# A change to a kernel

A Trainium2 kernel in raw Bass. Each change is traced through the code before it is run; then its result is given, and at the end why.

## The inputs

From the reference program:

~~~python
D_MODEL = 1024
BATCH = 1
SEQ = 256
DEPTH = 2
CHUNK = 64
N_A = DEPTH // 2
N_B = DEPTH - N_A
RET_HEADS = 4
RET_DK = D_MODEL // RET_HEADS
RET_DV = 2 * RET_DK
RET_V = RET_HEADS * RET_DV
MLA_HEADS = 8
QK_NOPE = 128
QK_ROPE = 64
V_HEAD = 128
Q_LORA = 256
KV_LORA = 128
Q_BLOCK = 128
N_EXPERTS = 16
N_GROUPS = 4
EXPERTS_PER_GROUP = N_EXPERTS // N_GROUPS
TOP_K = 2
D_EXPERT = 512
ROPE_THETA = 10000.0
EPS = 1e-6
kernel_name = "yoco_retention_mla_grouped_moe"
_drawn_inputs = setup_inputs
def setup_inputs(seed: int = 0) -> dict:
    key = jax.random.key(seed)
    ks = jax.random.split(key, 32)
    f32 = jnp.float32
    D = D_MODEL
    def nrm(k, shape, fan_in, mult=1.0):
        return jax.random.normal(k, shape, f32) * (mult * fan_in ** -0.5)
    def gain(k, shape):
        return 1.0 + 0.02 * jax.random.normal(k, shape, f32)
    offset = jax.random.randint(ks[2], (BATCH, 1), 0, 4096, dtype=jnp.int32)
    positions = offset + jnp.arange(SEQ, dtype=jnp.int32)[None, :]
    return {
        "x": jax.random.normal(ks[0], (BATCH, SEQ, D), f32),
        "c": jax.random.normal(ks[1], (BATCH, D), f32),
        "positions": positions,
        "w_mod": nrm(ks[3], (DEPTH, D, 6 * D), D, 0.5),
        "b_mod": 0.02 * jax.random.normal(ks[4], (DEPTH, 6 * D), f32),
        "norm_mix": gain(ks[5], (DEPTH, D)),
        "norm_ffn": gain(ks[6], (DEPTH, D)),
        "ret_w_in": nrm(ks[7], (N_A, D, 2 * D + 2 * RET_V), D),
        "ret_w_out": nrm(ks[8], (N_A, RET_V, D), RET_V),
        "w_mod_kv": nrm(ks[9], (D, 2 * D), D, 0.5),
        "b_mod_kv": 0.02 * jax.random.normal(ks[10], (2 * D,), f32),
        "norm_kv": gain(ks[11], (D,)),
        "mla_w_kv_a": nrm(ks[12], (D, KV_LORA + QK_ROPE), D),
        "mla_kv_norm": gain(ks[13], (KV_LORA,)),
        "mla_w_kv_b": nrm(ks[14], (KV_LORA, MLA_HEADS * (QK_NOPE + V_HEAD)), KV_LORA),
        "mla_w_q_a": nrm(ks[15], (N_B, D, Q_LORA), D),
        "mla_q_norm": gain(ks[16], (N_B, Q_LORA)),
        "mla_w_q_b": nrm(ks[17], (N_B, Q_LORA, MLA_HEADS * (QK_NOPE + QK_ROPE)), Q_LORA),
        "mla_w_o": nrm(ks[18], (N_B, MLA_HEADS * V_HEAD, D), MLA_HEADS * V_HEAD),
        "router_w": nrm(ks[19], (D, N_EXPERTS), D),
        "router_b": 0.01 * jax.random.normal(ks[20], (N_EXPERTS,), f32),
        "moe_w_gate": nrm(ks[21], (DEPTH, N_EXPERTS, D, D_EXPERT), D),
        "moe_w_up": nrm(ks[22], (DEPTH, N_EXPERTS, D, D_EXPERT), D),
        "moe_w_down": nrm(ks[23], (DEPTH, N_EXPERTS, D_EXPERT, D), D_EXPERT),
        "final_norm": gain(ks[24], (D,)),
    }
def setup_inputs(seed=0):
    import zlib
    import numpy as np
    out = dict(_drawn_inputs(seed))
    spreads = {}
    factors = {'b_mod_kv': 4.69,
     'norm_kv': 8.0,
     'mla_kv_norm': 8.0,
     'mla_q_norm': 8.0,
     'final_norm': 2.86}
    for name, (base, spread) in spreads.items():
        noise = np.random.default_rng([zlib.crc32(name.encode()), seed]).standard_normal(out[name].shape)
        drawn = base * np.exp(spread * noise) if base else spread * noise
        out[name] = __import__('jax').numpy.asarray(drawn.astype(out[name].dtype))
    for name, factor in factors.items():
        out[name] = (out[name] * factor).astype(out[name].dtype)
    return out
~~~

## The kernel

This version passes the check below. Parts that the changes do not touch are left out, as marked.

~~~python
from contextlib import ExitStack
import numpy as np
import concourse.bass as bass
from concourse import mybir
F32 = mybir.dt.float32
I32 = mybir.dt.int32
ALU = mybir.AluOpType
ACT = mybir.ActivationFunctionType
AX = mybir.AxisListType
P = 128
D = 1024
KT = D // P
SEQ = 256
# ... lines 14 to 16 left out
MH, NOPE, ROPE, VH = 8, 128, 64, 128
HALF = ROPE // 2
QL, KVL = 256, 128
NE, NG, EG = 16, 4, 4
DE = 512
PAIRS = NE // 2
SLOTS = 64
ROUNDS = SEQ // SLOTS
ASSIGNED = 2 * SEQ
MOST_ROUNDS = 15
CH = 64
SOFT = float(NOPE + ROPE) ** -0.5
# ... lines 29 to 36 left out
C_ROW = C_SUM4 + NE
# ... lines 38 to 44 left out
def constants():
# ... lines 46 to 60 left out
    c[:, C_FREQ + 1] = np.tile(10000.0 ** (-i[:HALF] / HALF), P // HALF)
# ... lines 62 to 75 left out
ROW_OF = {v: (g, r) for g, pair in enumerate(ROW_PAIRS) for r, v in enumerate(pair)}
# ... lines 77 to 89 left out
STREAM = [("mod", 0), ("mod", 1), ("win", 0), ("win", 1), ("win", 2), ("mod", 2), ("mod", 3)]
# ... lines 91 to 101 left out
        STREAM += [("mod", m) for m in range(FIRST_MOD, _m)]
assert _m == LATE_MOD
STREAM += [("wout", i) for i in range(4)]
# ... lines 105 to 110 stand in the diff
OUTSIDE = sum(BUFFERS[0][m % len(BUFFERS[0])] != IN_RING for m in range(6 * PAIRS))
ARENA = 12544
MLA_AT = N_RET + 6 * PAIRS - OUTSIDE
MLA_ITEMS = [("kva", 0), ("qa", 0), ("mod", LATE_MOD), ("mod", LATE_MOD + 1), ("kvb", 0), ("qb", 0)]
# ... lines 115 to 117 left out
AT = {item: i for i, item in enumerate(STREAM)}
AT.update({item: MLA_AT + i for i, item in enumerate(MLA_ITEMS)})
# ... lines 120 to 132 left out
def build_kernel(nc, t, out):
    with ExitStack() as ctx:
# ... lines 135 to 141 left out
        xe = sb("xe", [P, KT * ASSIGNED + SLOTS])
        xnT = xe[:, 0:KT * SEQ].rearrange("p (k s) -> p k s", k=KT)
# ... lines 144 to 166 left out
        extra = xe[:, KT * SEQ:2 * KT * SEQ]
# ... lines 168 to 200 left out
        at = [0]
        def take(n):
            at[0] += n
            assert at[0] <= ARENA, at[0]
            return arena[:, at[0] - n:at[0]]
        trig, decay = take(1024), take(1024)
        early_free = arena[:, 0:2048]
        pick_all = trig.rearrange("p (t s) -> p t s", t=TT)
        trig = trig.rearrange("p (w f s) -> p w f s", w=2, f=2)
        kept = at[0]
        columns = decay[:, 0:ASSIGNED]
        spare = ARENA - 6144
        outside = [[arena[:, spare:spare + 2048], arena[:, spare + 2048:spare + 4096]],
                   [arena[:, spare + 4096:spare + 6144], acc[:].rearrange("p t d -> p (t d)")],
                   [extra, xnT.rearrange("p k s -> p (k s)")],
# ... lines 216 to 218 left out
        yT_late = take(2048).rearrange("p (k s) -> p k s", s=SEQ)
        inner = take(384)
        prod = take(1024).rearrange("p (f s) -> p f s", f=2)
        at[0] = spare
        qT = take(2048).rearrange("p (k s) -> p k s", s=SEQ)
        kT = take(2048).rearrange("p (k s) -> p k s", s=SEQ)
        vh = take(2048).rearrange("p (b t n) -> p b t n", b=2, t=TT)
# ... lines 226 to 234 left out
        at[0] = kept
        xgT = take(1024).rearrange("p (k s) -> p k s", s=P)
        sil = take(DE)
        hid = take(DE)
        hid_flat = take(DE)
        hidT = hid_flat.rearrange("p (k s) -> p k s", s=P)
        yg = take(D)
        parts = sil[:, 0:SEQ]
        pick = take(256).rearrange("p (t s) -> p t s", t=TT)
        pick_last = take(256).rearrange("p (t s) -> p t s", t=TT)
        pickT = take(256).rearrange("p (t s) -> p t s", t=TT)
        assert at[0] <= spare
        at[0] = kept
        hnT = take(2048).rearrange("p (k s) -> p k s", s=SEQ)
        oT = hnT
        small = take(14)
# ... lines 251 to 253 left out
        knT = take(2048).rearrange("p (k s) -> p k s", s=SEQ)
        vm = take(2048).rearrange("p (t n) -> p t n", t=TT)
# ... lines 256 to 263 stand in the diff
        prob, probT = y[:, :, 0:384], y[:, :, 384:768]
        bank = [ctx.enter_context(nc.psum_tensor(f"bank{i}", [P, 512], F32)) for i in range(8)]
        mla_bank = bank[4:] + bank[:4]
# ... lines 267 to 272 left out
        firsts = [extra.rearrange("p (t d) -> p t d", t=TT), y[:]]
        def tok(tt):
            return slice(tt * P, (tt + 1) * P)
# ... lines 276 to 279 left out
            else:
                half = outside[b - RING + (2 if l and b - RING >= 2 else 0)][f]
            return half.rearrange("p (k n) -> p k n", k=(4 if m % 6 < 4 else 2))
# ... lines 283 to 289 stand in the diff
        gains_in, gcol_copied = sem("gains_in"), sem("gcol_copied")
        x_in = [sem(f"x_in{i}") for i in range(TT)]
        small_in, pos_in, cst_in, gb_in, fn_in, router_in = (
# ... lines 293 to 318 left out
        rope_w, kr_copied = sem("rope_w"), sem("kr_copied")
        ck_raw, kr_raw, lat_sq, lat_ms, lat_root, lat_norm, lat_turned, ckT_ready, qaT_ready = (
            sem(n) for n in ("ck_raw", "kr_raw", "lat_sq", "lat_ms", "lat_root", "lat_norm",
                             "lat_turned", "ckT_ready", "qaT_ready"))
        kv_done, lat_act, lat_dve, qb_done, kr_mult, kr_ready, qr_ready = (
            sem(n) for n in ("kv_done", "lat_act", "lat_dve", "qb_done", "kr_mult",
                             "kr_ready", "qr_ready"))
# ... lines 326 to 332 left out
        S = {n: sem(n) for n in MOE}
# ... lines 334 to 336 left out
        def out_block(i, a, n):
            w = slot(AT[("wout", i)]).rearrange("p (k n) -> p k n", k=4)
            return w[:, 2 * a:2 * a + 2, n * 512:(n + 1) * 512]
        def out_rows(i, tt, a):
            return yTs[i // 2][:, 4 * (i % 2) + 2 * a:4 * (i % 2) + 2 * a + 2, tok(tt)]
        def row_sums(i):
            return gate[:, 2 + i % 2, :].rearrange("p (i k s) -> p i k s", i=4, k=2)
        w_first, w_fourth = (extra[:, 1024 * i:1024 * i + 1024].rearrange("p (k n) -> p k n", k=2) for i in range(2))
        class Count:
            def __init__(self, s):
                self.s, self.n = s, 0
            def step(self, eng, ins):
                self.n += 1
                ins.then_inc(self.s, 1)
                eng.wait_ge(self.s, self.n)
        block = ctx.enter_context(nc.Block())
        @block.sync
        def _(sp):
            def source(kind, n):
# ... lines 356 to 367 left out
                if kind == "kva":
                    return t["mla_w_kv_a"].rearrange("(p k) n -> p k n", p=P)
                if kind == "qa":
                    return t["mla_w_q_a"][0].rearrange("(p k) n -> p k n", p=P)
                if kind == "kvb":
                    return t["mla_w_kv_b"].rearrange("(k p) n -> p k n", p=P)
                if kind == "qb":
# ... lines 375 to 377 left out
            def load(i, src, halves=(0, 1)):
                if len(src.shape) == 4:
                    dst = slot(i).rearrange("p (a k n) -> p a k n", a=2, k=2)
# ... lines 381 to 384 left out
                dst = slot(i)[:, 0:k * n].rearrange("p (k n) -> p k n", k=k)
                for f in halves:
                    ks, ns = slice(0, k), slice(f * n // 2, (f + 1) * n // 2)
                    if k > 1:
                        ks, ns = slice(f * k // 2, (f + 1) * k // 2), slice(0, n)
                    sp.dma_start(dst[:, ks, ns], src[:, ks, ns]).then_inc(landed[f][i % RING], 16)
            def matrix(l, pair, j):
                w = t[("moe_w_gate", "moe_w_up", "moe_w_down")[j // 2]][l]
                w = w[bass.ds(pair * 2 + j % 2, 1)]
                if j < 4:
                    return w.rearrange("e (p k) n -> p (e k) n", p=P)
                return w.rearrange("e (a p k) n -> p (e a) k n", p=P, a=2)
# ... lines 397 to 403 stand in the diff
                sp.wait_ge(s, v)
            sp.dma_start(rows[0:1, :], t["c"]).then_inc(small_in, 16)
            sp.dma_start(rows[1:13, :], t["b_mod"].rearrange("l (r c) -> (l r) c", c=D)).then_inc(small_in, 16)
            for tt in range(TT):
                sp.dma_start(h[:, tt, :], t["x"][0, tok(tt), :]).then_inc(x_in[tt], 16)
            def first(kind, n, halves=(0, 1)):
                load(AT[(kind, n)], source(kind, n), halves)
            first("mod", 0)
            first("mod", 1)
            first("win", 0, (0,))
            first("win", 1, (0,))
            first("mod", 2)
            released(0)
            first("mod", 3)
            first("win", 2, (0,))
            for r in range(EARLY):
                first("win", r, (1,))
            for i in range(AT[("win", EARLY)], N_RET):
# ... lines 422 to 424 left out
            for l in range(2):
# ... lines 426 to 431 left out
                def outside_down():
                    if l == 0:
                        sp.wait_ge(o_done, 2 * RH)
                    else:
                        sp.wait_ge(att_o, MH)
# ... lines 437 to 477 left out
                def begun_behind(pair):
                    if len(ended) == pair:
                        ended.append(sp.value_load(bounds[l][0:1, pair + 1:pair + 2], min_val=pair + 1, max_val=ROUNDS * PAIRS * (l + 1)))
                    return ended[pair]
# ... lines 482 to 501 left out
            for tt in range(TT):
                sp.wait_ge(h_ready, 8 + tt + 1)
                sp.dma_start(out[0, tok(tt), :], acc[:, tt, :]).then_inc(stored, 16)
            sp.wait_ge(stored, 16 * TT)
        @block.tensor
        def _(pe):
            def arrived(i, extra=None, halves=(0, 1)):
                v = 16 * (i // RING + 1)
                for f in halves:
                    pe.wait_ge(landed[f][i % RING], v if extra is None else extra * 16 + v)
# ... lines 512 to 541 left out
            def mod_parts_of(m):
                i = AT[("mod", m)]
                w = slot(i).rearrange("p (k n) -> p k n", k=KT)
# ... lines 545 to 562 left out
            def row_sum(v, b):
                pe.wait_ge(mod_sum, 2 * v + 2)
                at = C_ROW + P - 1 - ROW_OF[v][1]
# ... lines 566 to 641 left out
            for r in range(EARLY, 12):
# ... lines 643 to 646 left out
                pair = (bank[0], bank[1]) if r % 2 == 0 else (bank[2], bank[3])
# ... lines 648 to 712 left out
            for i in range(OUT_BLOCKS):
                pe.wait_ge(yT_copied, 2 * i + 2)
                first, end = i == 0, i == OUT_BLOCKS - 1
# ... lines 716 to 724 left out
            for i in range(OUT_BLOCKS):
                first, end = i == 0, i == OUT_BLOCKS - 1
# ... lines 727 to 744 left out
            def experts(l):
                n = 1 + 2 * l
                begin0 = pe.value_load(bounds[0][0:1, PAIRS:PAIRS + 1], min_val=PAIRS, max_val=ROUNDS * PAIRS) if l else 0
                def turn_h(tt, f):
                    for j in range(4):
                        k = 4 * f + j
                        at = bank[(5, 6, 7, 4)[2 * tt + f]][:, j * P:(j + 1) * P]
                        if tt == 1 and f == 1 and j >= 2:
                            at = bank[6][:, (j - 2) * P:(j - 1) * P]
# ... lines 754 to 814 left out
                second = pe.value_load(bounds[l][0:1, 1:2], min_val=1, max_val=ROUNDS * PAIRS * (l + 1))
# ... lines 816 to 819 left out
                def rounds(pair, begin, end, here, w, last=False):
                    chosen_slots = pick_last if last else pick
                    with pe.Fori(begin, end) as u:
                        pe.wait_ge(S["picked"], u + pair + (PAIRS - 1) * l + (0 if last else 1))
# ... lines 824 to 840 left out
                        for tt in range(TT):
                            ins = pe.matmul(info_bank[:, SEQ:SEQ + 4], chosen_slots[:, tt, :], table[:, tt, :, bass.ds(pair * 2, 2)],
# ... lines 843 to 931 left out
                def bound(at, least):
                    return pe.value_load(bounds[l][0:1, at], min_val=least, max_val=ROUNDS * PAIRS * (l + 1))
                begin, end = begin0, second
                for pair in range(PAIRS):
                    if pair:
                        begin, end = end, bound(slice(pair + 1, pair + 2), pair + 1)
                    if pair == PAIRS - 1:
                        pe.wait_ge(picked_last, 3 * l + 3)
                    rounds(pair, begin, end, lambda j, f: landed_in(6 * pair + j, f), lambda j, k: weight(6 * pair + j, k), last=(pair == PAIRS - 1))
# ... lines 941 to 943 left out
            def item(name, k):
                i = AT[(name, 0)]
                arrived(i)
                return slot(i)
            kva = item("kva", 0)[:, 0:KT * 192].rearrange("p (k n) -> p k n", k=KT)
            pe.wait_ge(xn_dve, 8)
            pe.wait_ge(xn_act, 8)
            for tt in range(TT):
                for k in range(KT):
                    ins = pe.matmul(mla_bank[4][:, tt * 192:(tt + 1) * 192], hnT[:, k, tok(tt)], kva[:, k, :],
                                    start=(k == 0), stop=(k == KT - 1))
            ins.then_inc(ck_raw, 1)
            qa = item("qa", 0)[:, 0:KT * QL].rearrange("p (k n) -> p k n", k=KT)
            pe.wait_ge(xn_dve, 12)
            pe.wait_ge(xn_act, 12)
            for tt in range(TT):
                for k in range(KT):
                    ins = pe.matmul(mla_bank[6][:, tt * QL:(tt + 1) * QL], xnT[:, k, tok(tt)], qa[:, k, :],
# ... lines 962 to 965 left out
                for f in range(2):
                    for at in range(TT):
                        ins = pe.transpose(mla_bank[5][:, f * SEQ + at * P:f * SEQ + (at + 1) * P],
                                           kr_s[:, at, f].rearrange("p c n -> p (c n)"), ident)
                ins.then_inc(kr_raw, 1)
            ins.then_inc(kr_raw, 1)
            pe.wait_ge(mod_sum, LATE_MOD + 2)
            pe.wait_ge(kr_mult, 2)
# ... lines 974 to 976 left out
            for tt in range(TT):
                ins = pe.transpose(mla_bank[7][:, tok(tt)], cn[:, tt, :], ident)
            ins.then_inc(lat_turned, 1)
# ... lines 980 to 983 left out
            ins.then_inc(lat_turned, 1)
            kvb = item("kvb", 0)[:, 0:2048].rearrange("p (h n) -> p h n", h=MH)
            pe.wait_ge(ckT_ready, 1)
            for b in range(4):
                if b == 2:
                    pe.wait_ge(mod_stored, MOD_STORED[(10, 1)])
                for j in range(2):
                    ins = pe.matmul(mla_bank[1 + b][:, j * SEQ:(j + 1) * SEQ], kvb[:, 2 * b + j, 0:NOPE], ckT, start=True, stop=True)
                ins.then_inc(kv_done, 1)
            pe.wait_ge(kr_mult, 2)
            pe.wait_ge(qaT_ready, 2)
            for tt in range(TT):
                for n in range(2):
                    b = (5, 6, 7, 0)[2 * tt + n]
                    ins = pe.matmul(mla_bank[b][:], ckT[:, tok(tt)], kvb[:, 4 * n:4 * n + 4, NOPE:NOPE + VH], start=True, stop=True)
                    ins.then_inc(kv_done, 1)
# ... lines 1000 to 1011 stand in the diff
                if b % 2 == 0:
                    pe.wait_ge(lat_act, b // 2 + 1)
                else:
                    pe.wait_ge(lat_dve, b // 2 + 1)
                for j in range(2):
                    for k in range(2):
                        ins = pe.matmul(mla_bank[1 + b][:, j * SEQ:(j + 1) * SEQ], qb[:, k, 2 * b + j, 0:NOPE], qaT[:, k, :],
                                        start=(k == 0), stop=(k == 1))
                ins.then_inc(qb_done, 1)
            def scores(hd):
                b = att_bank[hd % 3]
                if hd >= 3:
                    pe.wait_ge(att_exp, 2 * (hd - 2))
                for tt in range(TT):
# ... lines 1026 to 1034 stand in the diff
                pe.wait_ge(att_prob, 2 * (hd + 1))
                if hd >= 2:
                    pe.wait_ge(probT_ready, hd - 1)
                for j in range(3):
                    ins = pe.transpose(b[:, tok(j)], prob[:, hd % 2, tok(j)], ident)
# ... lines 1040 to 1049 left out
            pe.wait_ge(kr_mult, 6)
            pe.wait_ge(lat_act, 6)
            pe.wait_ge(lat_dve, 6)
            pe.wait_ge(qr_ready, 2)
            pe.wait_ge(kr_ready, 5)
            scores(0)
            scores(1)
            for hd in range(MH):
                if hd + 2 < MH:
# ... lines 1059 to 1062 left out
            attend(MH - 1)
            pe.wait_ge(att_exp, 2 * MH)
            pe.wait_ge(oT_ready, MH)
            for i in range(2):
                w = item(f"wo{i}", 0).rearrange("p (k n) -> p k n", k=4)
                for tt in range(TT):
                    for n in range(2):
                        for kk in range(4):
                            ins = pe.matmul(mla_bank[(5, 7, 0, 4)[2 * tt + n]][:], oT[:, 4 * i + kk, tok(tt)],
# ... lines 1072 to 1087 left out
        def _(act):
# ... lines 1089 to 1093 left out
            act.dma_start(late[4:5, :], t["norm_kv"].unsqueeze(0)).then_inc(gains_in, 16)
            act.dma_start(gains[0:1, :], t["mla_kv_norm"].rearrange("(r c) -> r c", c=P)).then_inc(gains_in, 16)
            act.dma_start(gains[1:3, :], t["mla_q_norm"].rearrange("l (r c) -> (l r) c", c=P)).then_inc(gains_in, 16)
            def late_loads():
                act.dma_start(cst[:, C_TRI:C_DECAY], t["constants"][:, C_TRI:C_DECAY]).then_inc(router_in, 16)
                act.dma_start(decay, t["constants"][:, C_DECAY:C_COLUMN]).then_inc(router_in, 16)
                act.wait_ge(cpad_cleared, 2)
                act.dma_start(wr[:, :, 0:NE], t["router_w"].rearrange("(k p) n -> p k n", p=P)).then_inc(router_in, 16)
                act.dma_start(br[:], t["router_b"].unsqueeze(0).to_broadcast([P, NE])).then_inc(router_in, 16)
                gate_bias(0)
            def gate_bias(l):
                for i, g in enumerate((2, 5)):
                    act.dma_start(gate[:, 2 * l + i, :], t["b_mod"][l:l + 1, g * D:(g + 1) * D].to_broadcast([P, D])).then_inc(gb_in, 16)
# ... lines 1107 to 1114 left out
            def squares_behind(l):
                total = act.value_load(bounds[l][0:1, PAIRS:PAIRS + 1], min_val=PAIRS, max_val=ROUNDS * PAIRS * (l + 1))
                for i in range(4):
                    n2, tt = i // 2, i % 2
                    c = slice(n2 * 512, (n2 + 1) * 512)
# ... lines 1120 to 1153 left out
            def modulate_half(f):
# ... lines 1155 to 1157 left out
                for k in (4 * f + 2, 4 * f + 3):
                    A(xnT[:, k, :], xnT[:, k, :], ACT.Identity, bias=modc[:, k:k + 1],
                      scale=scale[:, 0, k:k + 1]).then_inc(xn_act, 1)
            for b in (1, 3):
                act.wait_ge(y_turned, b + 1)
                A(xnT[:, 2 * b:2 * b + 2, :].rearrange("p k s -> p (k s)"), bank[b][:], ACT.Copy).then_inc(raw_act, 1)
            modulate_half(0)
            act.dma_start(posi, t["positions"].to_broadcast([P, SEQ])).then_inc(pos_in, 16)
            modulate_half(1)
            act.wait_ge(angles_ready, 2)
            A(trig[:, :, 1, :], rem, ACT.Sin).then_inc(trig_ready, 1)
            A(trig[:, :, 0, :], crem, ACT.Sin).then_inc(trig_ready, 1)
# ... lines 1170 to 1201 left out
            def experts(l):
# ... lines 1203 to 1206 left out
                def copy_turned(b, q):
                    act.wait_ge(h_turned, 4 * l + q + 1)
                    A(xnT[:, 4 * (q % 2):4 * (q % 2) + 4, tok(q // 2)], bank[b][:].rearrange("p (k s) -> p k s", k=4), ACT.Copy).then_inc(ht_act, 1)
# ... lines 1210 to 1226 left out
                A(xnT[:, 6:8, tok(1)], bank[6][:, 0:2 * P].rearrange("p (k s) -> p k s", k=2), ACT.Copy).then_inc(ht_act, 1)
# ... lines 1228 to 1233 left out
                def out_all(first):
                    for k in range(1, KT, 2):
                        act.wait_ge(S["gathered"], first * 2 + k + 1)
                        A(xe[:, k * ASSIGNED:(k + 1) * ASSIGNED], bank[(0, 5, 3, 6)[k % 4]][:], ACT.Identity,
                          bias=modc[:, MOD_COL[l] + 24 + k:MOD_COL[l] + 25 + k],
                          scale=scale[:, 1 + 2 * l, k:k + 1]).then_inc(S["xg_act"], 1)
                def round_of(u, last):
                    info_bank = bank[5 if l else 6]
                    if l == 0:
                        act.wait_ge(S["gathered"], u * 2 + 2)
                        for j in range(4):
                            k = 4 + j
                            ins = A(xgT[:, k, :], bank[5][:, tok(j)], ACT.Identity,
# ... lines 1247 to 1254 left out
                    for e in range(2):
                        r = slice(e * 64, (e + 1) * 64)
# ... lines 1257 to 1279 left out
            modulate(2, xnT, 2, MOD_COL[1])
            act.wait_ge(ck_raw, 1)
            for tt in range(TT):
                raw = mla_bank[4][:, tt * 192 + KVL:(tt + 1) * 192].rearrange("p (f n) -> p f n", f=2)
                A(kr_s[:, tt], raw.unsqueeze(2).to_broadcast([P, 2, 4, HALF]), ACT.Copy).then_inc(kr_copied, 1)
            for tt in range(TT):
                A(cn[:, tt, :], mla_bank[4][:, tt * 192:tt * 192 + KVL], ACT.Square, accum_out=msq[:, tt:tt + 1]).then_inc(lat_sq, 1)
            for tt in range(TT):
                act.wait_ge(kr_raw, 2)
# ... lines 1289 to 1291 left out
            act.wait_ge(lat_turned, 1)
            A(ckT, mla_bank[7][:, 0:SEQ], ACT.Copy, scale=lat_gain[:, 0:1]).then_inc(ckT_ready, 1)
            act.wait_ge(rope_w, 1)
            for b in (1, 3):
                act.wait_ge(kv_done, b)
                A(knT[:, 2 * (b - 1):2 * b, :], mla_bank[b][:].rearrange("p (k s) -> p k s", k=2), ACT.Copy).then_inc(lat_act, 1)
            for b in (0, 2):
# ... lines 1299 to 1305 stand in the diff
                if hd >= 2:
                    act.wait_ge(prob_turned, hd - 1)
                b = att_bank[hd % 3]
                for tt in range(TT):
                    s = slice(0, P) if tt == 0 else slice(P, P + SEQ)
# ... lines 1311 to 1321 left out
            for hd in range(MH):
                if hd + 1 < MH:
# ... lines 1324 to 1327 left out
            act.dma_start(gate[:, 0, :], t["final_norm"].unsqueeze(0).to_broadcast([P, D])).then_inc(fn_in, 16)
            head_out(MH - 1)
# ... lines 1330 to 1335 left out
        def _(dve):
            own = Count(dstep)
            def inverse_rms(n, tt):
                one = slice(tt, tt + 1)
# ... lines 1340 to 1368 left out
            own.step(dve, dve.memset(xe[:, KT * ASSIGNED:KT * ASSIGNED + SLOTS], 0.0))
# ... lines 1370 to 1374 left out
            for f in range(2):
                dve.wait_ge(y_turned, 2 * f + 1)
                dve.tensor_copy(xnT[:, 4 * f:4 * f + 2, :].rearrange("p k s -> p (k s)"), bank[2 * f][:]).then_inc(raw_dve, 1)
# ... lines 1378 to 1381 left out
            scale_steps = Count(scales_ready)
# ... lines 1383 to 1391 left out
            def first_scales(f):
                k = slice(4 * f, 4 * f + 4)
# ... lines 1394 to 1396 left out
            def modulate_half(f):
                dve.wait_ge(mod_stored, 2 * f + 2)
                dve.wait_ge(raw_dve, f + 1)
                for k in (4 * f, 4 * f + 1):
                    dve.tensor_scalar(xnT[:, k, :], xnT[:, k, :], scale[:, 0, k:k + 1], modc[:, k:k + 1],
                                      ALU.mult, ALU.add).then_inc(xn_dve, 1)
            def first_sums():
                for m in (2, 3):
                    i = AT[("mod", m)]
                    w = slot(i).rearrange("p (k n) -> p k n", k=KT)
# ... lines 1407 to 1428 left out
            steps = Count(mod_step)
# ... lines 1430 to 1436 left out
            own.step(dve, dve.tensor_scalar(turns, turns, nearest, None, ALU.subtract))
            first = 6.28125
            second = float(np.float32(round((2 * np.pi - first) * 2 ** 22) / 2 ** 22))
            third = float(2 * np.pi - first - second)
            own.step(dve, dve.scalar_tensor_tensor(rem, turns, -first, ang, ALU.mult, ALU.add))
            own.step(dve, dve.scalar_tensor_tensor(rem, turns, -second, rem, ALU.mult, ALU.add))
# ... lines 1443 to 1447 left out
            def mod_main(m, ks=(0, 1, 2, 3)):
                v, half = divmod(m, 2)
                i = AT[("mod", m)]
                w = slot(i).rearrange("p (k n) -> p k n", k=4)
# ... lines 1452 to 1501 left out
            for r in range(12):
# ... lines 1503 to 1525 left out
                if r >= 4 and r % 2 == 1:
# ... lines 1527 to 1535 left out
                    for tt in range(TT):
                        dve.tensor_scalar(on[:, tt, :].rearrange("p (k j) -> p j k", k=4), bank[2 + tt][:].rearrange("p (j k) -> p j k", k=4),
                                          mv[:, tt, 0:1], rstd[:, tt:tt + 1], ALU.subtract, ALU.mult).then_inc(o_norm, 1)
# ... lines 1539 to 1620 left out
            def experts(l):
# ... lines 1622 to 1624 left out
                dve.tensor_copy(xnT[:, 0:4, tok(1)], bank[7][:].rearrange("p (k s) -> p k s", k=4)).then_inc(ht_dve, 1)
                dve.wait_ge(h_turned, 4 * l + 4)
                dve.tensor_copy(xnT[:, 4:6, tok(1)], bank[4][:, 0:2 * P].rearrange("p (k s) -> p k s", k=2)).then_inc(ht_dve, 1)
# ... lines 1628 to 1661 left out
                def window_starts():
                    R = 2 * MOST_ROUNDS + 1
                    first = boundf[0:1, 0:PAIRS]
# ... lines 1665 to 1669 left out
                    at = sil[0:1, 0:2 * R].rearrange("p (u e) -> p u e", e=2)
# ... lines 1671 to 1681 left out
                def windows_of(u):
                    return [dve.value_load(starts[0:1, bass.ds(u * 2 + e, 1)], min_val=0, max_val=ASSIGNED) for e in range(2)]
                def windows(begins, half, rows=None, gathered=False):
                    for e, begin in enumerate(begins):
                        s = slice(e * SLOTS, (e + 1) * SLOTS)
                        if half == 0:
                            ins = dve.tensor_copy(xgT[:, 0:4, s], xe[:, bass.ds(begin, 4 * ASSIGNED)].rearrange("p (k s) -> p k s", k=4)[:, :, 0:SLOTS])
                        else:
                            ins = dve.tensor_copy(xgT[:, 4:7, s], xe[:, bass.ds(begin + 4 * ASSIGNED, 3 * ASSIGNED)].rearrange("p (k s) -> p k s", k=3)[:, :, 0:SLOTS])
# ... lines 1691 to 1694 left out
                        if half:
                            ins = dve.tensor_copy(xgT[:, 7, s], xe[:, bass.ds(begin + 7 * ASSIGNED, SLOTS)])
                    ins.then_inc(S["xg_dve"], 1)
                own.step(dve, dve.tensor_tensor(biased[:], score[:], br[:].unsqueeze(1).to_broadcast([P, TT, NE]), ALU.add))
                flat = biased[:].rearrange("p t (g e) -> p (t g) e", g=NG)
                def ranks(values, groups, dst):
                    n = groups * EG * EG
                    ahead = cmp1[:, 0:n].rearrange("p (g i j) -> p g i j", i=EG, j=EG)
                    mine = values.unsqueeze(3).to_broadcast([P, groups, EG, EG])
                    theirs = values.unsqueeze(2).to_broadcast([P, groups, EG, EG])
                    tie = cst[:, C_EARLIER:C_EARLIER + EG * EG].unsqueeze(1).to_broadcast([P, groups, EG * EG])
                    own.step(dve, dve.tensor_tensor(ahead, theirs, mine, ALU.subtract))
# ... lines 1707 to 1715 left out
                dve.scalar_tensor_tensor(chosen[:].rearrange("p t (g e) -> p (t g) e", g=NG),
                                         rank[:].rearrange("p (g e) -> p g e", e=EG), 2.0,
                                         grank[:].unsqueeze(2).to_broadcast([P, G, EG]), ALU.is_lt, ALU.mult).then_inc(chosen_ready, 1)
# ... lines 1719 to 1722 left out
                own.step(dve, dve.tensor_tensor(combine, combine, den[:].unsqueeze(2).to_broadcast([P, TT, NE]), ALU.mult))
# ... lines 1724 to 1728 left out
                own.step(dve, dve.tensor_tensor(over, most[0:1, 0, :].unsqueeze(2).to_broadcast([1, PAIRS, ROUNDS - 1]),
                                                cst[0:1, C_OVER:C_OVER + ROUNDS - 1].unsqueeze(1).to_broadcast([1, PAIRS, ROUNDS - 1]), ALU.is_gt))
# ... lines 1731 to 1743 left out
                dve.tensor_tensor(pick.rearrange("p t (e s) -> p t e s", e=2), slots0.unsqueeze(1).unsqueeze(1).to_broadcast(four),
                                  place[:, :, 0:2].unsqueeze(3).to_broadcast(four), ALU.is_equal).then_inc(S["picked"], 1)
# ... lines 1746 to 1772 left out
                    dve.sem_inc(S["h_added"], 3)
# ... lines 1774 to 1778 left out
                        dve.tensor_tensor(a, bank[(2, 3, 0, 1)[i]][:], a, ALU.add).then_inc(S["h_added"], 1)
                def round_of(u, last):
                    if l == 0:
                        dve.wait_ge(S["gathered"], u * 2 + 1)
                        for k in range(4):
                            ins = dve.tensor_scalar(xgT[:, k, :], bank[4][:, tok(k)], scale[:, 1 + 2 * l, k:k + 1],
# ... lines 1785 to 1791 left out
                    for f in range(2):
                        s = slice(f * 256, (f + 1) * 256)
# ... lines 1794 to 1804 left out
                        dve.scalar_tensor_tensor(h[:], part[:], first_time[:], h[:], ALU.mult, ALU.add).then_inc(S["h_added"], 1)
# ... lines 1806 to 1817 left out
                    for n2 in range(2):
                        s = slice(n2 * 512, (n2 + 1) * 512)
# ... lines 1820 to 1835 left out
            normed_h()
            modulate(2, hnT, 4, MOD_COL[2])
            modulate(2, xnT, 2, MOD_COL[1])
# ... lines 1839 to 1848 stand in the diff
            dve.wait_ge(lat_root, 1)
            own.step(dve, dve.reciprocal(rstd[:, 0:4], root[:, 0:4]))
            for tt in range(TT):
# ... lines 1852 to 1854 left out
            dve.wait_ge(lat_turned, 2)
# ... lines 1856 to 1859 left out
            for b in (2, 4):
                mod_main(22, (b // 2 - 1,))
                dve.wait_ge(rope_w, 1)
                dve.wait_ge(kv_done, b)
                dve.tensor_copy(knT[:, 2 * (b - 1):2 * b, :], mla_bank[b][:].rearrange("p (k s) -> p k s", k=2)).then_inc(lat_dve, 1)
            for b in (1, 3):
                dve.wait_ge(kv_done, 4 + b + 1)
# ... lines 1867 to 1881 stand in the diff
                m = smax[:, hd % 3, :]
                dve.wait_ge(att_score, hd + 1)
                if hd >= 3:
                    dve.wait_ge(att_exp, 2 * (hd - 2))
                for s in (slice(CH, P), slice(P + 3 * CH, P + 4 * CH)):
                    dve.tensor_scalar(b[0:CH, s], b[0:CH, s], -3e38, None, ALU.add).then_inc(att_masked, 1)
                for tt, s in enumerate((slice(0, P), slice(P, P + SEQ))):
# ... lines 1889 to 1892 left out
            def head_scale(hd):
                dve.wait_ge(att_exp, 2 * (hd + 1))
                own.step(dve, dve.reciprocal(srec[:, hd % 2, :], ssum[:, hd % 2, :]))
                for tt, s in enumerate((slice(0, P), slice(P, P + SEQ))):
# ... lines 1897 to 1900 left out
            for hd in range(MH):
                head_scale(hd)
                if hd + 2 < MH:
# ... lines 1904 to 1917 left out
        def _(pool):
            pool.memset(cpad[:].rearrange("p k n -> p (k n)"), 0.0).then_inc(cpad_cleared, 1)
            pool.memset(wr[:].rearrange("p k n -> p (k n)"), 0.0).then_inc(cpad_cleared, 1)
            for n in range(8):
# ... lines 1922 to 1925 left out
                pool.tensor_tensor(dst[:, k, :], prod[:, 0, 0:SEQ], prod[:, 1, SEQ:2 * SEQ], ALU.subtract)
                pool.tensor_tensor(dst[:, k + 1, :], prod[:, 1, 0:SEQ], prod[:, 0, SEQ:2 * SEQ], ALU.add).then_inc(rope_done, 1)
            def into_h(s):
                for i in range(3):
                    tt, n = i // 2, i % 2
                    c = slice(n * 512, (n + 1) * 512)
# ... lines 1932 to 1938 left out
            def experts(l):
# ... lines 1940 to 1951 left out
                def bound(at, least):
                    return pool.value_load(bounds[l][0:1, at], min_val=least, max_val=ROUNDS * PAIRS * (l + 1))
                def next_slots(u, pair):
                    hold(S["info_done"], u + 2)
                    hold(S["slots_ready"], PAIRS * l + pair + u + 1)
                    pool.tensor_scalar(slot_id[:], slot_id[:], float(SLOTS), None, ALU.add).then_inc(S["slots_ready"], 1)
                    hold(S["slots_ready"], PAIRS * l + pair + u + 2)
                    pick_of(pick, slot_id[:], place_two).then_inc(S["picked"], 1)
                    hold(S["picked"], (PAIRS - 1) * l + pair + u + 2)
# ... lines 1961 to 1982 left out
                def issue_done(j):
                    if l:
                        hold(S["issued"], bound(slice(0, 1), PAIRS) + 5 + j)
# ... lines 1986 to 1990 left out
                with pool.Fori(bound(slice(0, 1), 0) if l else 0, bound(slice(1, 2), 1)) as u:
# ... lines 1992 to 1994 left out
                with pool.Fori(1, PAIRS - 1) as pair:
                    begin = bound(bass.ds(pair, 1), 1)
                    end = bound(bass.ds(pair + 1, 1), 1)
                    pool.tensor_copy(slot_id[:], slots0)
                    pool.tensor_copy(place_two[:], place[:, :, bass.ds(pair * 2, 2)]).then_inc(S["slots_ready"], 1)
                    hold(S["slots_ready"], PAIRS * l + pair + begin + 1)
                    pick_of(pick, slot_id[:], place_two).then_inc(S["picked"], 1)
                    hold(S["picked"], (PAIRS - 1) * l + pair + begin + 1)
                    with pool.Fori(begin, end) as u:
                        rows_out(u)
                        next_slots(u, pair)
                        row_ids(u)
                first = bound(slice(PAIRS - 1, PAIRS), PAIRS - 1)
                rows_out(first)
                hold(S["scattered"], first * 16 + 16 * (l + 1))
                pool.tensor_scalar(row_id[:], ones[:, 0:1], float(NO_ROW), None, ALU.mult).then_inc(row_none, 1)
                pool.wait_ge(row_none, l + 1)
                with pool.Fori(bound(slice(PAIRS - 1, PAIRS), PAIRS - 1), bound(slice(PAIRS, PAIRS + 1), PAIRS)) as u:
# ... lines 2013 to 2019 left out
                    hold(S["scattered"], u * 16 + 16 * (l + 2))
                pool.sem_inc(S["slots_ready"], 1)
            into_h(0)
# ... lines 2023 to 2045 stand in the diff
_INS = ["x", "c", "positions", "w_mod", "b_mod", "norm_mix", "norm_ffn", "ret_w_in", "ret_w_out", "w_mod_kv",
        "b_mod_kv", "norm_kv", "mla_w_kv_a", "mla_kv_norm", "mla_w_kv_b", "mla_w_q_a", "mla_q_norm", "mla_w_q_b",
        "mla_w_o", "router_w", "router_b", "moe_w_gate", "moe_w_up", "moe_w_down", "final_norm"]
# ... lines 2049 to 2060 left out
~~~

## The check

Each version is built for the chip and then run in the instruction-level simulator with its race detector on. The run must end, and the outputs must be finite and agree with the reference within bounds. A version can fail by a data race, a semaphore race, a deadlock, NaN or inf, wrong values, a read of memory that it has not written, or a refusal by the build. The simulator fills memory that was never written with NaN and refuses most reads of bytes that still belong to an earlier tile.

## Change 1, to the kernel above

~~~diff
--- before.py
+++ after.py
@@ -105,6 +105,7 @@
 N_RET = len(STREAM)
 OUT_BLOCKS = 3
 RAW, MIXED, SUMS = 2, 5, 8
+TABLE_STEPS = 8
 OUT_PRODUCTS = OUT_BLOCKS * (RAW + MIXED)
 IN_RING = -1
 BUFFERS = [[IN_RING] * 4 + [0, 1] + [IN_RING] * 2 + [2, 3]] * 2
@@ -256,8 +257,9 @@
         qnT = take(2048).rearrange("p (k s) -> p k s", s=SEQ)
         ckT = take(256)
         qaT = take(512).rearrange("p (k s) -> p k s", s=SEQ)
-        krT = xnT.rearrange("p k s -> p (k s)").rearrange("p (g f s) -> p g f s", g=4, f=2)
-        qrT = take(1024).rearrange("p (f g s) -> p f g s", f=2, g=2)
+        krT = xnT[:, 2, :]
+        qrT = take(1024).rearrange("p (t s) -> p t s", t=4)
+        turned_cos = decay[:, ASSIGNED:ASSIGNED + SEQ]
         mprod = acc[:].rearrange("p t d -> p (t d)").rearrange("p (i s) -> p i s", i=4)
         cn = take(256).rearrange("p (t n) -> p t n", t=TT)
         qn = xnT[:, 0:2, :]
@@ -283,7 +285,7 @@
         def slot(i):
             return ring[:, i % RING, :]
         kr_s = slot(MLA_AT)[:, 2048:2560].rearrange("p (t f c n) -> p t f c n", t=TT, f=2, c=4)
-        qr_w = slot(AT[("qb", 0)])[:, 3072:4096].rearrange("p (f k n) -> p f k n", f=2, k=2)
+        qr_w = extra.rearrange("p (f k n) -> p f k n", f=2, k=2)
         landed = [[sem(f"landed{f}_{i}") for i in range(RING)] for f in range(2)]
         outside_in = [[sem(f"outside_in{f}_{i}") for i in range(4)] for f in range(2)]
         wo_used = sem("wo_used")
@@ -397,7 +399,7 @@
             def released(i):
                 kind, n = STREAM[i] if i < N_RET else MLA_ITEMS[i - MLA_AT]
                 s, v = {"mod": (mod_sum, n + 1), "win": (win_done, 2 * n + 2), "wout": (wo_used, OUT_BLOCKS * RAW + MIXED * (n + 1)),
-                        "kva": (kr_raw, 1), "qa": (kr_raw, 2), "kvb": (kv_done, 8), "qb": (qb_done, 6),
+                        "kva": (kr_raw, 1), "qa": (kr_raw, 2), "kvb": (kv_done, 8), "qb": (qb_done, 8),
                         "wo0": (wo_used, OUT_PRODUCTS + 1), "wo1": (mix_done, 8)}[kind]
                 if (kind, n) == ("wout", 3):
                     s, v = mix_done, 4
@@ -1000,12 +1002,12 @@
             qb = item("qb", 0)[:, 0:2 * 1536].rearrange("p (k h n) -> p k h n", k=2, h=MH)
             pe.wait_ge(lat_act, 4)
             pe.wait_ge(lat_dve, 4)
-            for f in range(2):
-                pe.wait_ge(rope_w, 2 + f)
-                for g in range(2):
+            pe.wait_ge(rope_w, 1 + TABLE_STEPS + 2)
+            for pair in range(MH // 2):
+                for f in range(2):
                     for k in range(2):
-                        ins = pe.matmul(mla_bank[5 + f][:, g * SEQ:(g + 1) * SEQ],
-                                        qr_w[:, f, k, g * P:(g + 1) * P],
+                        ins = pe.matmul(mla_bank[(5, 6, 7, 0)[pair]][:, f * SEQ:(f + 1) * SEQ],
+                                        qr_w[:, f, k, pair * P:(pair + 1) * P],
                                         qaT[:, k, :], start=(k == 0), stop=(k == 1))
                 ins.then_inc(qb_done, 1)
             for b in range(4):
@@ -1026,9 +1028,8 @@
                     o = b[:, 0:P] if tt == 0 else b[:, P:P + SEQ]
                     keys = slice(0, P * (tt + 1))
                     pe.matmul(o, qnT[:, hd, tok(tt)], knT[:, hd, keys], start=True, stop=False)
-                    for f in range(2):
-                        ins = pe.matmul(o, qrT[:, f, hd // 4, tok(tt)], krT[:, hd % 4, f, keys],
-                                        start=False, stop=(f == 1))
+                    both = slice(64 * (hd % 2), 64 * (hd % 2) + 64)
+                    ins = pe.matmul(o, qrT[both, hd // 2, tok(tt)], krT[both, keys], start=False, stop=True)
                 ins.then_inc(att_score, 1)
             def turn_probs(hd):
                 b = mla_bank[1 + hd % 2]
@@ -1299,7 +1300,7 @@
                 act.wait_ge(kv_done, 4 + b + 1)
                 A(vm[:, b // 2, 0:512], mla_bank[5 + b][:], ACT.Copy).then_inc(lat_act, 1)
             for b in (1, 3):
-                act.wait_ge(qb_done, 2 + b)
+                act.wait_ge(qb_done, 4 + b)
                 A(qnT[:, 2 * (b - 1):2 * b, :], mla_bank[b][:].rearrange("p (k s) -> p k s", k=2), ACT.Copy).then_inc(lat_act, 1)
             def head_exp(hd):
                 act.wait_ge(att_max, hd + 1)
@@ -1839,10 +1840,9 @@
             mod_main(20)
             mod_main(21)
             dve.wait_ge(kr_raw, 1)
-            for i in range(2):
-                w = trig[:, 1, i:i + 1, :].to_broadcast([P, 2, SEQ])
-                dve.tensor_tensor(mprod[:, i, :].rearrange("p (f s) -> p f s", f=2),
-                                  mla_bank[5][:].rearrange("p (f s) -> p f s", f=2), w, ALU.mult).then_inc(kr_mult, 1)
+            dve.wait_ge(rope_w, 1 + TABLE_STEPS)
+            dve.tensor_tensor(mprod[:, 0, :].rearrange("p (f s) -> p f s", f=2),
+                              mla_bank[5][:].rearrange("p (f s) -> p f s", f=2), trig[:, 1], ALU.mult).then_inc(kr_mult, 2)
             dve.wait_ge(lat_sq, 4)
             dve.tensor_scalar(var[:, 0:2], msq[:, 0:2], 1.0 / KVL, EPS, ALU.mult, ALU.add).then_inc(lat_ms, 1)
             dve.tensor_scalar(var[:, 2:4], msq[:, 2:4], 1.0 / QL, EPS, ALU.mult, ALU.add).then_inc(lat_ms, 1)
@@ -1867,15 +1867,13 @@
                 dve.tensor_copy(vm[:, b // 2, 512:1024], mla_bank[(5, 6, 7, 0)[b]][:]).then_inc(lat_dve, 1)
             mod_main(22, (2, 3))
             dve.wait_ge(kr_ready, 5)
-            for f in range(2):
-                dve.wait_ge(qb_done, 1 + f)
-                for i in range(2):
-                    w = trig[:, 1, i:i + 1, :].to_broadcast([P, 2, SEQ])
-                    dve.tensor_tensor(mprod[:, 2 * f + i, :].rearrange("p (f s) -> p f s", f=2),
-                                      mla_bank[5 + f][:].rearrange("p (f s) -> p f s", f=2), w, ALU.mult).then_inc(kr_mult, 1)
+            for pair in range(MH // 2):
+                dve.wait_ge(qb_done, 1 + pair)
+                dve.tensor_tensor(mprod[:, pair, :].rearrange("p (f s) -> p f s", f=2),
+                                  mla_bank[(5, 6, 7, 0)[pair]][:].rearrange("p (f s) -> p f s", f=2), trig[:, 1], ALU.mult).then_inc(kr_mult, 1)
             mod_main(23, (0, 1))
             for b in (2, 4):
-                dve.wait_ge(qb_done, 2 + b)
+                dve.wait_ge(qb_done, 4 + b)
                 dve.tensor_copy(qnT[:, 2 * (b - 1):2 * b, :], mla_bank[b][:].rearrange("p (k s) -> p k s", k=2)).then_inc(lat_dve, 1)
             def head_max(hd):
                 b = att_bank[hd % 3]
@@ -2023,23 +2021,30 @@
             router_rows(0)
             experts(0)
             pool.sem_inc(rope_w, 1)
-            qb = slot(AT[("qb", 0)])[:, 0:3072].rearrange("p (k h n) -> p k h n", k=2, h=MH)
+            cos, sin = trig[:, 1, 0, :], trig[:, 1, 1, :]
+            first, second = ([slice(64 * i + 32 * f, 64 * i + 32 * f + 32) for i in range(2)] for f in range(2))
+            at = Count(rope_w)
+            at.n = 1
+            for r in first:
+                at.step(pool, pool.tensor_scalar(sin[r, :], sin[r, :], -1.0, None, ALU.mult))
+            for r in second:
+                at.step(pool, pool.tensor_copy(turned_cos[r, :], cos[r, :]))
+                at.step(pool, pool.tensor_copy(cos[r, :], sin[r, :]))
+                at.step(pool, pool.tensor_copy(sin[r, :], turned_cos[r, :]))
+            qb = slot(AT[("qb", 0)])[:, 0:3072].rearrange("p (h n) -> p h n", h=2 * MH)
             for f in range(2):
                 pool.wait_ge(landed[f][AT[("qb", 0)] % RING], 16 * (AT[("qb", 0)] // RING + 1))
             for f in range(2):
-                pool.tensor_copy(qr_w[:, f].rearrange("p k (h n) -> p k h n", h=MH),
-                                 qb[:, :, :, NOPE + f * HALF:NOPE + (f + 1) * HALF]).then_inc(rope_w, 1)
+                w = qb[:, :, NOPE + f * HALF:NOPE + (f + 1) * HALF]
+                pool.tensor_copy(qr_w[:, f].rearrange("p k n -> p (k n)").rearrange("p (h d n) -> p h d n", h=2 * MH, d=2),
+                                 w.unsqueeze(2).to_broadcast([P, 2 * MH, 2, HALF])).then_inc(rope_w, 1)
             pool.wait_ge(kr_mult, 2)
             pool.wait_ge(lat_turned, 2)
-            pool.memset(xnT.rearrange("p k s -> p (k s)"), 0.0).then_inc(kr_ready, 1)
-            pool.wait_ge(kr_ready, 1)
-            for g in range(4):
-                q = slice(32 * g, 32 * g + 32)
-                pool.tensor_tensor(krT[q, g, 0, :], mprod[q, 0, 0:SEQ], mprod[q, 1, SEQ:2 * SEQ], ALU.subtract)
-                pool.tensor_tensor(krT[q, g, 1, :], mprod[q, 1, 0:SEQ], mprod[q, 0, SEQ:2 * SEQ], ALU.add).then_inc(kr_ready, 1)
-            pool.wait_ge(kr_mult, 6)
-            pool.tensor_tensor(qrT[:, 0, :, :].rearrange("p g s -> p (g s)"), mprod[:, 0, :], mprod[:, 3, :], ALU.subtract).then_inc(qr_ready, 1)
-            pool.tensor_tensor(qrT[:, 1, :, :].rearrange("p g s -> p (g s)"), mprod[:, 1, :], mprod[:, 2, :], ALU.add).then_inc(qr_ready, 1)
+            pool.tensor_tensor(krT, mprod[:, 0, 0:SEQ], mprod[:, 0, SEQ:2 * SEQ], ALU.add).then_inc(kr_ready, 5)
+            for i in range(2):
+                pool.wait_ge(kr_mult, 4 + 2 * i)
+                m = mprod[:, 2 * i:2 * i + 2, :].rearrange("p t (f s) -> p t f s", f=2)
+                pool.tensor_tensor(qrT[:, 2 * i:2 * i + 2, :], m[:, :, 0, :], m[:, :, 1, :], ALU.add).then_inc(qr_ready, 1)
             into_h(1)
             router_rows(1)
             experts(1)
~~~

### Trace

1. Hunks in order.
- New `TABLE_STEPS = 8`.
- `krT` becomes `xnT[:, 2, :]` [128,256]; `qrT` is [128,4,256] in the same 1024 floats; `turned_cos` is `decay[:, 512:768]`.
- `qr_w` moves from the qb slot to `extra` (2048 floats).
- The `released` target for qb becomes `qb_done` 8.
- PE waits `rope_w` 11 and computes four pair products in `mla_bank` 5, 6, 7, 0.
- `scores` does one K=64 product instead of two K=128 ones.
- ACT and DVE qnT copies wait `qb_done` 4+b.
- DVE kr and qr products use `trig[:, 1]`; `kr_mult` steps are 2, then 1 four times.
- Pool rewrites the tables, copies weights doubled, and adds; `kr_ready` rises by 5 at once, `qr_ready` by 1 twice.

2. Tables. The old `krT` subtracted x2·t1 from x1·t0, so t0 is cos and t1 is sin. `first` is rows 0-31 and 64-95; `second` is rows 32-63 and 96-127. After the steps, plane 0 holds cos on first rows and sin on second; plane 1 holds -sin on first and cos on second. The second rows are never negated, and `cos` is saved before it is overwritten. The `C_FREQ + 1` column is tiled four times over 32 rows, so every group has the same frequencies. x1·plane0 + x2·plane1 gives x1cos-x2sin on first rows and x1sin+x2cos on second. That is the rotation.

3. Counts of `rope_w`. `sem_inc` gives 1; `at.n = 1`; two first steps give 2 and 3; two groups of three give 4 to 9. DVE waits 1+8 = 9. The two weight copies give 10 and 11, and PE waits 11. Each table step is followed by its own wait, so in-place reads on the Pool see finished data. The waits for `rope_w` 1 on ACT and DVE still mean that experts(0) has ended on Pool.

4. Weights. `qb` viewed as 16 groups of 192 matches (k h); 3072/16 = 192. `w` is [P,16,32], broadcast to [P,16,2,32]; the destination is 16·2·32 = 1024 floats, equal to 2·512. Columns 0:128 of one k are head 0 twice, then head 1 twice; pair 3 reads 384:512, heads 6 and 7. Bank `f` half holds x1 or x2 on all four 32-row groups. The key side has `kr_s` with c=4, the same replication, so rows 64:128 repeat rows 0:64.

5. Is `extra` free when Pool writes it? `outside[2]` names it for layer 0 weights. `first("mod", 3)` is item 6 and waits `released(0)`, so RING looks to be 6. qb is item MLA_AT+5, and its slot was last held by MLA_AT-1, the last in-ring expert item. In `BUFFERS[0]`, entry 2 is at m%10 = 8, whose last use is m = 38; m = 47 is in the ring. PE runs m = 38 in pair 6 before m = 47 in pair 7, and the qb load follows that release. Pool waits `landed` for qb before its first copy. PE's earlier reads of `extra` are therefore ordered. Layer 1 writes `xe` through `out_all` after its own PE gathers, which come after the `qr_w` reads. The users of `firsts[0]` are left out; `first_sums` for m = 2, 3 suggests early use.

6. Is `trig` or `turned_cos` in use elsewhere? `columns` ends at `ASSIGNED` = 512, and `turned_cos` starts there and ends at 768 of 1024. `pick_all` aliases `trig`, but the tables already had to survive until the MLA products, so its use belongs to layer 1, after DVE's reads in program order. Retention reads precede experts(0). No printed line conflicts.

7. PSUM. The v products also used banks 5, 6, 7, 0. ACT copies 5 and 7 (`lat_act` 3, 4); DVE copies 6 and 0 (`lat_dve` 3, 4). PE waits 4 on both before pair 0, so all four banks are clear. DVE alone then reads the four, and PE waits `kr_mult` 6 before `scores(0)`. In each bank the f = 0 group closes before f = 1 starts, so clearing its bits loses nothing.

8. `qb_done`: the increment stands in the pair loop, so 1 to 4; the nope blocks give 5 to 8. ACT b = 1, 3 waits 5, 7 and DVE b = 2, 4 waits 6, 8, each the block filling `mla_bank[b]`. Release at 8 covers the last PE read; Pool's qb reads ended before PE passed 11.

9. `kr_mult`: 2 after the key product, then 3, 4, 5, 6. Pool's i = 0 waits 4 (pairs 0, 1), i = 1 waits 6 (pairs 2, 3). `qrT[:, 0:2]` and `[:, 2:4]` match. DVE overwrites `mprod[:, 0]` only after `kr_ready` 5, now raised by the one add that reads it.

10. Are increments of 2 and 5 legal on a compute instruction? The Trainium skill's overview says that compute semaphores go by 1, set against 16 for DMA. Its text reads as the usual step; the kernel's `dve.sem_inc(S["h_added"], 3)` shows a larger step on a semaphore instruction. This stays a residual risk for the build. Each jump lands in one increment, so no wait sees part of it.

11. `krT` overwrites `xnT[:, 2, :]`. PE's qa products read xnT before the qn transposes, and `lat_turned` 2 follows those. Dropping the memset leaves no unwritten bytes read: `krT[both, keys]` covers only columns 0:256 of the written plane, on all rows.

12. `scores`: head hd uses rows 64·(hd%2) of plane hd//2, both operands starting at 0 or 64. Head 5 reads plane 2, rows 64:128, which is pair 2's second head. The Trainium skill's PSUM page warns of different row tiles of one tiling mode in one bank. Here one head keeps one 64-row tile in its bank, adjacent heads take different `att_bank` entries, and heads hd and hd+3, which share an entry with different row tiles, are kept apart by PE's `att_exp` wait. The stop flag falls on the second product.

13. Cycle check. DVE's new wait on `rope_w` 9 needs Pool past experts(0), and no table step waits on MLA work. Pool then needs qb landed, which needs only expert releases. `kr_mult` 2 frees PE for `lat_turned`, which frees Pool for `kr_ready` 5. No loop closes.

14. Weighing: counts, layout and bank reuse agree. The riskiest new access is the Pool write of `qr_w` in `extra`, closed by `pool.wait_ge(landed[f][AT[("qb", 0)] % RING], ...)`. What remains is unseen use of `extra` and the larger increments. The expectation is a pass.

Verdict before the run: it passes the check (chance of passing: 82 in 100).

### Result

The version failed with a data race.

~~~text
RaceCondition: Single-core race (core 0)
WRITE(xe) without proper synchronization with prior op READ(xe) which is DVE instruction #350, but this WRITE is only synchronized with DVE instructions through #346.
Prior Instruction I-5172 : DVE TensorScalarPtr wait:S[h_added]>=R[DVE_tmp_5169] out=[dt.float32@h_set:[[2048, 128], [1, 2048]]] in=[dt.float32@xe_set+2048:[[4160, 128], [1, 2048]], dt.float32@first_time_set:[[1, 128], [1, 1]], dt.float32@h_set:[[2048, 128], [1, 2048]]] op0=AluOpType.mult reverse0=False op1=AluOpType.add reverse1=False apply_transpose=False is_tensor_scalar_addr=False is_scalar_tensor_tensor=True is_tensor_tensor_scan=False negate_second_output=False  update:S[h_added]++1
Current Instruction I-6331 :  PL TensorCopy wait:S[landed1_5]>=192 out=[dt.float32@xe_set+2048:[[4160, 128], [1, 1024]]] in=[dt.float32@ring_set+20608:[[24576, 128], [192, 16], [0, 2], [1, 32]]]  update:S[rope_w]++1
~~~

## Trying a fix

The prior operation is a DVE `scalar_tensor_tensor` into `h` with `first_time`, reading `xe` 2048 to 4095. That is `extra`, the view in `firsts[0]`. The current one is Pool's first `qr_w` copy: its output starts at 2048 with 1024 floats, its input at ring offset 20608 = 5·4096 + 128. Pool's wait on `landed` proves the qb load, not DVE #350; Pool's order reaches only #346. Step 5 argued from weights and left `firsts[0]` open. The change to `qr_w = extra...` set this off. Pool needs a DVE count raised after that read. `kr_mult` 2 suits: DVE raises it after its experts(0) code and behind `kr_raw` 1, and it needs only `rope_w` 9, finished before the copies. Moving the existing wait also covers the second copy.

~~~diff
--- before.py
+++ after.py
@@ -2032,4 +2032,5 @@
                 at.step(pool, pool.tensor_copy(cos[r, :], sin[r, :]))
                 at.step(pool, pool.tensor_copy(sin[r, :], turned_cos[r, :]))
+            pool.wait_ge(kr_mult, 2)
             qb = slot(AT[("qb", 0)])[:, 0:3072].rearrange("p (h n) -> p h n", h=2 * MH)
             for f in range(2):
@@ -2039,5 +2040,4 @@
                 pool.tensor_copy(qr_w[:, f].rearrange("p k n -> p (k n)").rearrange("p (h d n) -> p h d n", h=2 * MH, d=2),
                                  w.unsqueeze(2).to_broadcast([P, 2 * MH, 2, HALF])).then_inc(rope_w, 1)
-            pool.wait_ge(kr_mult, 2)
             pool.wait_ge(lat_turned, 2)
             pool.tensor_tensor(krT, mprod[:, 0, 0:SEQ], mprod[:, 0, SEQ:2 * SEQ], ALU.add).then_inc(kr_ready, 5)
~~~

DVE's key product follows #350 in its queue, so `kr_mult` 2 orders both weight copies after the read. The product waits for `rope_w` 9, which Pool reaches before the moved wait; PE needs `rope_w` 11 only after work that already required `kr_mult` 2, so no cycle appears. The counts are unchanged. What remains is a left-out later use of `extra`, such as `w_first` or `w_fourth`, and values not yet compared. A pass is likely. Chance of passing: 80 in 100.

The patched version passed the check.

The pass confirms the missing order and shows no second fault in the simulator; the patched version was not run on a chip. The line on which DVE calls `experts(0)` is left out, so its place before the key product was inferred; the pass agrees with it. The moved wait cures the fault and keeps the whole change. It gives up the chance for the `qr_w` copies to run before DVE's key product. The forecast's worry over `w_first` and `w_fourth` was a guess at left-out lines, and the run reported no race there.

## Why change 1 failed

The rule that decides is the message's: a write must be synchronised with the earlier read of the same bytes. In the passing kernel `qr_w` lay in qb's own ring slot, so these copies wrote nothing to `extra`, and a wait for the qb load was enough.

A chip could give wrong values: the Trainium skill's page "Trainium Architecture — The Big Picture" says that engines run independently unless a semaphore joins them, so an early copy could put weights into `h`. How often it would happen was not measured.

The trace in hindsight. Step 5 went wrong where it set DVE aside with "The users of `firsts[0]` are left out; `first_sums` for m = 2, 3 suggests early use". `first_sums` handles `mod` blocks and says nothing about `firsts`. The printed `scalar_tensor_tensor` with `part[:]` and `first_time[:]` stands inside DVE's `experts(l)`, in full `h` shape, as `firsts[0]` has. Listing Pool's waits between `experts(0)` and the copy would then have shown no DVE semaphore among them.

Step 14 repeated the error: it picked the right access, but named the `landed` wait as its close.

Step 10's doubt over increments of 2 and 5 is answered for build and simulator: the patched version keeps both. Step 5's placing of qb in the ring holds: the message's input offset falls in slot 5.

To carry over. When scratch data moves into a buffer with several aliases, list every engine that last reads or writes each alias and find, before the new write, a wait that follows that access, directly or through another engine. A wait for a DMA whose load was released by PE proves nothing about a DVE reader beyond what PE, and SP which issued the load, had waited for.
